# A change to a kernel

A Trainium2 kernel in Tile for eight cores. Each change is traced through the code before it is run; then its result is given, and at the end why.

## The inputs

From the reference program:

~~~python
D_MODEL = 2048
BATCH = 1
SEQ = 256
DEPTH = 2
GRID_W = 64
CTX_LEN = 256
N_MIXERS = 2
MIXER_MLA = 0
MIXER_FOURIER = 1
N_MLA_LAYERS = (DEPTH + 1) // 2
N_FNO_LAYERS = DEPTH // 2
N_HEADS = 16
Q_LORA = 512
KV_LORA = 512
QK_NOPE = 128
QK_ROPE = 64
V_DIM = 128
ROPE_BASE = 10000.0
Q_BLOCK = 128
SM_SCALE = (QK_NOPE + QK_ROPE) ** -0.5
FNO_GROUPS = 8
FNO_GROUP_DIM = D_MODEL // FNO_GROUPS
D_FF = 5632
CONV_W = 3
NORM_EPS = 1e-6
N_MOD = 6
kernel_name = "hybrid_mla_fnet_convffn_dit"
_drawn_inputs = setup_float32
def setup_float32(seed: int = 0) -> dict:
    key = jax.random.key(0)
    ks = jax.random.split(key, 20)
    nrm = jax.random.normal
    f32 = jnp.float32
    D = D_MODEL
    return {
        "x": nrm(ks[0], (BATCH, SEQ, D), f32),
        "c": nrm(ks[1], (BATCH, D), f32),
        "ctx": nrm(ks[2], (BATCH, CTX_LEN, D), f32),
        "c_ctx": nrm(ks[3], (D,), f32),
        "ada_w": nrm(ks[4], (DEPTH, D, N_MOD * D), f32) * D ** -0.5,
        "ada_b": nrm(ks[5], (DEPTH, N_MOD * D), f32) * 0.02,
        "norm1_g": 1.0 + 0.02 * nrm(ks[6], (DEPTH, D), f32),
        "norm2_g": 1.0 + 0.02 * nrm(ks[7], (DEPTH, D), f32),
        "mla_w_dqkv": nrm(ks[8], (N_MLA_LAYERS, D, Q_LORA + KV_LORA + QK_ROPE), f32) * D ** -0.5,
        "mla_q_norm_g": 1.0 + 0.02 * nrm(ks[9], (N_MLA_LAYERS, Q_LORA), f32),
        "mla_kv_norm_g": 1.0 + 0.02 * nrm(ks[10], (N_MLA_LAYERS, KV_LORA), f32),
        "mla_w_uq": nrm(ks[11], (N_MLA_LAYERS, Q_LORA, N_HEADS * (QK_NOPE + QK_ROPE)), f32) * Q_LORA ** -0.5,
        "mla_w_ukv": nrm(ks[12], (N_MLA_LAYERS, KV_LORA, N_HEADS * (QK_NOPE + V_DIM)), f32) * KV_LORA ** -0.5,
        "mla_w_o": nrm(ks[13], (N_MLA_LAYERS, N_HEADS * V_DIM, D), f32) * (N_HEADS * V_DIM) ** -0.5,
        "fno_w": nrm(ks[14], (N_FNO_LAYERS, D, D), f32) * D ** -0.5,
        "ffn_w_up": nrm(ks[15], (DEPTH, D, 2 * D_FF), f32) * D ** -0.5,
        "ffn_conv_w": nrm(ks[16], (DEPTH, CONV_W, 2 * D_FF), f32) * CONV_W ** -0.5,
        "ffn_conv_b": nrm(ks[17], (DEPTH, 2 * D_FF), f32) * 0.02,
        "ffn_w_down": nrm(ks[18], (DEPTH, D_FF, D), f32) * D_FF ** -0.5,
        "final_norm_g": 1.0 + 0.02 * nrm(ks[19], (D,), f32),
    }
def setup_float32(seed=0):
    import zlib
    import numpy as np
    out = dict(_drawn_inputs(seed))
    spreads = {}
    factors = {'norm1_g': 6.941,
     'norm2_g': 2.841,
     'mla_q_norm_g': 8.0,
     'mla_kv_norm_g': 8.0,
     'ffn_conv_b': 3.589,
     'final_norm_g': 2.922}
    for name, (base, spread) in spreads.items():
        noise = np.random.default_rng([zlib.crc32(name.encode()), seed]).standard_normal(out[name].shape)
        drawn = base * np.exp(spread * noise) if base else spread * noise
        out[name] = __import__('jax').numpy.asarray(drawn.astype(out[name].dtype))
    for name, factor in factors.items():
        out[name] = (out[name] * factor).astype(out[name].dtype)
    return out
def setup_inputs():
    return {k: jnp.asarray(v).astype(jnp.bfloat16) for k, v in setup_float32(0).items()}
~~~

## The kernel

This version passes the check below. Parts that the changes do not touch are left out, as marked.

~~~python
import numpy as np
import ml_dtypes
import concourse.bass as bass
import concourse.tile as tile
from concourse import mybir
BF = mybir.dt.bfloat16
F32 = mybir.dt.float32
F16 = mybir.dt.float16
ALU = mybir.AluOpType
ACTF = mybir.ActivationFunctionType
AX = mybir.AxisListType
DEP = mybir.DependencyInfo(mybir.DependencyClass.Sync, mybir.DependencyReason.DATA)
G8 = [list(range(8))]
A8 = ("core_a", "core_b", "hbm")
D = 2048
EPS = 1e-6
DFF = 5632
FF = DFF // 8
# ... lines 19 to 34 left out
def _tables():
    n = np.arange(256)
    rows, cols = n // 64, n % 64
# ... lines 38 to 45 left out
    for base in (0, 32, 64, 96):
# ... lines 47 to 49 left out
    rotT = rot.T
    ident = np.eye(128)
    early = np.concatenate([ident, rotT], 1)
    trig = np.concatenate([cos, sin], 1)
    th = 2 * np.pi * ((n[:, None] * n[None, :]) % 256) / 256.0
    C, S = np.cos(th) / 16.0, np.sin(th) / 16.0
    cs_d = np.concatenate([C, S], 1).reshape(2, 128, 512).transpose(1, 0, 2).reshape(128, 1024)
    cs_n = np.concatenate([C, -S], 1).reshape(2, 128, 512).transpose(1, 0, 2).reshape(128, 1024)
    late = np.concatenate([cs_d, cs_n], 1)
    bf = ml_dtypes.bfloat16
    return early.astype(np.float32).astype(bf), trig.astype(np.float16), late.astype(np.float32).astype(bf)
class _K:
    def __init__(self, tc, ins, outs):
        self.tc, self.nc, self.ins, self.outs = tc, tc.nc, ins, outs
        self.loads = []
        self.ncoll = 0
    def load(self, out, in_):
# ... lines 67 to 71 left out
        for prev, m in reversed(self.loads):
            tot += m
            if tot > CAP:
                self.tc.add_manual_dep(i.ins, prev.ins.name, DEP, reason="window")
# ... lines 76 to 78 left out
    def coll(self, outs, sems):
        self.ncoll += 1
        return self.tc.collective(replica_groups=G8, shared_outs=outs, sems=sems)
    def run(self):
        tc, nc, ins = self.tc, self.nc, self.ins
        early_np, trig_np, late_np = _tables()
        early_d = nc.inline_tensor(early_np, name="early_tab")
        trig_d = nc.inline_tensor(trig_np, name="trig_tab")
        late_d = nc.inline_tensor(late_np, name="late_tab")
        import contextlib
        with contextlib.ExitStack() as st:
            P = lambda name, bufs=1: st.enter_context(tc.sbuf_pool(name=name, bufs=bufs))
            self.cp = P("const")
            self.wp = P("weights")
# ... lines 93 to 99 stand in the diff
        return self.psm.tile(list(shape), dt, name="smt", tag="smt", bufs=2)
    def rsq(self, out, in_, eps, lnk, name, shape):
        t = self.cp.tile(shape, F32, name=name)
        self.nc.scalar.activation(t[:], in_, ACTF.Ln, bias=eps)
        self.nc.scalar.activation(out[:], t[:], ACTF.Exp, scale=-0.5, bias=lnk)
    def body(self, early_d, trig_d, late_d):
        tc, nc, ins = self.tc, self.nc, self.ins
        cp, wp, tp = self.cp, self.wp, self.tp
# ... lines 108 to 138 stand in the diff
            src = ins["ada_w"][l, :, m * 2048 : (m + 1) * 2048][:, bass.ds(pid * 256, 256)]
            src = src.rearrange("(k p) n -> p k n", p=128)
            for q in range(4):
                self.load(w[:, q * 4 : q * 4 + 4, :], src[:, q * 4 : q * 4 + 4, :])
            ada[l, m] = w
        load_ada(0, 1)
        load_ada(0, 0)
        wdq = wp.tile([128, 2, 1152], BF, name="wdq")
# ... lines 147 to 150 left out
        wuq = wp.tile([128, 4, 384], BF, name="wuq")
# ... lines 152 to 155 left out
        wukv = wp.tile([128, 4, 512], BF, name="wukv")
        ksrc = ins["mla_w_ukv"].rearrange("o (t p) n -> p (o t) n", p=128)
        for q in range(2):
            self.load(wukv[:, q * 2 : q * 2 + 2, :], ksrc[:, q * 2 : q * 2 + 2, :])
        trig_o = T_([128, 2, 32], F16, "trig_o")
# ... lines 161 to 181 stand in the diff
        def load_upA(l):
            src = ins["ffn_w_up"][l]
            w = wp.tile([128, 16, 768], BF, name="upA", tag="upA", bufs=1)
            for q in range(8):
                for h in range(2):
                    s = src[q * 256 : (q + 1) * 256, h * DFF : (h + 1) * DFF][:, bass.ds(pid * FF, 384)]
                    self.load(w[:, q * 2 : q * 2 + 2, h * 384 : (h + 1) * 384], s.rearrange("(t p) n -> p t n", p=128))
            up[l, 0] = w
        def load_upB(l):
            src = ins["ffn_w_up"][l]
            w = wp.tile([128, 16, 640], BF, name="upB", tag="upB", bufs=1)
            for q in range(8):
                s = src[q * 256 : (q + 1) * 256, 0:DFF][:, bass.ds(pid * FF + 384, 320)]
                self.load(w[:, q * 2 : q * 2 + 2, 0:320], s.rearrange("(t p) n -> p t n", p=128))
                if q % 2:
                    sq = src[(q - 1) * 256 : (q + 1) * 256, DFF : 2 * DFF]
                    s = sq[:, bass.ds(pid * FF + 384, 256)]
                    self.load(w[:, q * 2 - 2 : q * 2 + 2, 384:640], s.rearrange("(t p) n -> p t n", p=128))
                    s = sq[:, bass.ds(pid * FF + 640, 64)]
                    self.load(w[:, q * 2 - 2 : q * 2 + 2, 320:384], s.rearrange("(t p) n -> p t n", p=128))
            up[l, 1] = w
        def load_dn(l):
            src = ins["ffn_w_down"][l]
            ws = []
            for jj in range(3):
                w = wp.tile([128, 2, 2048], BF, name="dnw", tag=f"dnw{jj}", bufs=1)
# ... lines 208 to 215 left out
        ones = T_([128, 128], BF, "ones")
        V.memset(ones[:], 1.0)
        epsD = T_([128, 4], F32, "epsD")
        V.memset(epsD[:, 3:4], float(np.log(512 ** 0.5)))
        V.memset(epsD[:, 1:2], 512 * EPS)
        mhalf = T_([128, 4], F32, "mhalf")
# ... lines 222 to 277 stand in the diff
        def gemv(l, m, both=False, out=None):
            w = ada[l, m]
            n = 2 if both else 1
            ps = self.sm([128, 2, 2])
# ... lines 282 to 293 left out
        def gvec(l, m, g, name, both=False, k=float(D) ** 0.5):
            o = mods[l, m]
            r = T_([128, 2, 2], F32, name)
            gs = T_([128, 2], F32, name + "s")
            V.tensor_scalar(gs[:], g, k, None, ALU.mult)
            for t in range(2):
# ... lines 300 to 419 stand in the diff
        t2 = tp.tile([128, 256], F32, name="t2", bufs=1)
        V.tensor_tensor(t1[:], qr[:], cosT, ALU.mult)
        V.tensor_tensor(t2[:], rot_ps[:], sinT, ALU.mult)
# ... lines 423 to 432 stand in the diff
        blocks = [(h, qt) for h in range(2) for qt in range(2)]
        pTs = [T_([128, 4, 256], BF, f"pTt{h}", f"pT{h}") for h in range(2)]
        pss, nms, ps_, dgs = {}, {}, {}, {}
        def scores(b):
            h, qt = b
# ... lines 438 to 442 left out
        def soft1(b):
            mx = tp.tile([128, 1], F32, name="mx", bufs=4)
            V.tensor_reduce(mx[:], pss[b][:], AX.X, ALU.max)
            nm = tp.tile([128, 1], F32, name="nm", bufs=4)
            V.tensor_scalar(nm[:], mx[:], -SM, None, ALU.mult)
            p = tp.tile([128, 512], BF, name="p", bufs=4)
            su = tp.tile([128, 1], F32, name="su", bufs=4)
            A.activation(p[:], pss[b][:], ACTF.Exp, bias=nm[:], scale=SM, accum_out=su[:])
            ps_[b], nms[b] = p, su
        def soft2(b):
            ri = tp.tile([128, 1], F32, name="ri", bufs=4)
            V.reciprocal(ri[:], nms[b][:])
            dg = tp.tile([128, 128], BF, name="dg", bufs=4)
            V.tensor_scalar(dg[:], ident, ri[:], None, ALU.mult)
            dgs[b] = dg
        def soft3(b):
            h, qt = b
            pt = self.mm([128, 4, 128])
            for kt in range(4):
                T.matmul(pt[:, kt, :], ps_[b][:, kt * 128 : (kt + 1) * 128], dgs[b][:], start=True, stop=True)
# ... lines 463 to 468 stand in the diff
                kt = kp * 2 + k2
# ... lines 470 to 491 stand in the diff
                A.copy(om[h][:], ops[:])
                inc = cc.remote_dma_broadcast_einops(oall[h][:], om[h][:], remote_sem=cc.sems[h],
                                                     repeat="R p f -> S p R f")
# ... lines 495 to 500 stand in the diff
        V.tensor_copy(cvv[:], cvp[:])
        def cw_(l, k, ct):
            if ct == 10:
                i = 60 + l * 3 + k
            else:
                i = ((ct % 2) * 6 + l * 3 + k) * 5 + ct // 2
            return cvv[:, i : i + 1]
        def cb_(l, ct):
            i = 86 + l if ct == 10 else 66 + ((ct % 2) * 2 + l) * 5 + ct // 2
            return cvv[:, i : i + 1]
        csum = {}
        for l in range(2):
            s = T_([128, 11], F32, f"csum{l}")
            for h in range(2):
                a = cvv[:, (h * 6 + l * 3) * 5 : (h * 6 + l * 3 + 3) * 5].rearrange("p (k j) -> p j k", k=3)
# ... lines 516 to 535 stand in the diff
                             start=t == 0, stop=t == 1)
            return ps
        def rstd_tok(view, name):
            tot = T_([128, 2], F32, name + "t")
            V.tensor_reduce(tot[:], view.rearrange("p r s -> p s r"), AX.X, ALU.add)
            r = T_([128, 2], F32, name)
            tote = T_([128, 2], F32, name + "e")
# ... lines 543 to 571 stand in the diff
                if t == 0:
                    ups[ct] = self.mm([128, 257])
                g, o = (0, (ct % 2) * 384 + (ct // 2) * 128) if ct < 6 else (1, (0, 384, 128, 512, 256)[ct - 6])
                for r in range(8):
                    T.matmul(ups[ct][:], up[l, g][:, 2 * r + t, o : o + 128], rcv[t][:, r, 0:257],
# ... lines 577 to 589 stand in the diff
                bb = tp.tile([128, 1], F32, name="bb", bufs=3)
                V.scalar_tensor_tensor(bb[:], ps[:, 256:257], csum[l][:, ct : ct + 1], cb_(l, ct), ALU.mult, ALU.add)
                a0 = tp.tile([128, 256], F32, name="a0", bufs=2)
                A.activation(a0[:], vt_[:, 1:257], ACTF.Identity, scale=cw_(l, 1, ct), bias=bb[:])
                a1 = tp.tile([128, 256], F32, name="a1", bufs=2)
# ... lines 595 to 609 left out
            with self.coll([y[:] for y in yr], 2) as cc:
                for t in range(2):
                    for s2 in range(4):
                        ps = self.mm([128, 2, 256])
                        for q in range(2):
                            s = s2 * 2 + q
                            f0 = s * 256 + t * 128
                            for j in range(6):
                                n = 128 if j < 5 else 64
                                T.matmul(ps[:, q, :], Wd[j // 2][0:n, j % 2, f0 : f0 + 128], act[0:n, j, :],
                                         start=j == 0, stop=j == 5)
# ... lines 621 to 628 stand in the diff
                ps = self.mm([128, 256])
                for r in range(8):
# ... lines 631 to 674 stand in the diff
            for t in range(2):
                ps = self.mm([128, 256])
                for s in range(2):
                    T.matmul(ps[:], ab[:, s, t * 128 : (t + 1) * 128], csn[:, s, 0:256], start=s == 0, stop=False)
                    T.matmul(ps[:], ab[:, s, 256 + t * 128 : 256 + (t + 1) * 128], csn[:, s, 256:512],
                             start=False, stop=False)
                for k in range(2):
                    T.matmul(ps[:, 0:1], csd[:, k, t * 128 : (t + 1) * 128], shf[:, k : k + 1],
                             start=False, stop=k == 1)
                A.copy(fm[t][:], ps[:])
                inc = cc.remote_dma_broadcast_einops(fall[t][:], fm[t][:], remote_sem=cc.sems[t],
# ... lines 686 to 707 stand in the diff
                tps = self.mm([128, 256], BF)
                for t in range(2):
                    T.transpose(tps[:, t * 128 : (t + 1) * 128], xg[:, t, s * 128 : (s + 1) * 128], ident)
                (A.copy if s else V.tensor_copy)(fp[s][:], tps[:])
                inc = cc.remote_dma_broadcast_einops(fr[s][:], fp[s][:], remote_sem=cc.sems[s], repeat="R p f -> S p R f")
            cc.wait_inc(cc.sems[2], i0, acquire=[fsr[:]])
            for s in range(2):
                cc.wait_inc(cc.sems[s], inc, acquire=[fr[s][:]])
# ... lines 716 to 728 left out
~~~

## The check

Each version is built for the chip and then run in the instruction-level simulator with its race detector on. The run must end, and the outputs must be finite and agree with the reference within bounds. A version can fail by a data race, a semaphore race, a deadlock, NaN or inf, wrong values, a read of memory that it has not written, or a refusal by the build. The simulator fills memory that was never written with NaN and refuses most reads of bytes that still belong to an earlier tile. Tile gives a tile its slot at its first write; tiles of one tag take their slots in the order in which the code first writes them, while other ready work may be reordered; a deadlock over slots is found when the kernel is built.

## Change 1, to the kernel above

~~~diff
--- before.py
+++ after.py
@@ -93,7 +93,9 @@
             self.tp = P("work", 2)
             self.psp = st.enter_context(tc.psum_pool(name="ps", bufs=6))
             self.psm = st.enter_context(tc.psum_pool(name="psm", bufs=1))
-            self.body(early_d, trig_d, late_d)
+            ET = mybir.EngineType
+            with tc.manual_schedule(engines={ET.PE, ET.Activation, ET.DVE, ET.Pool, ET.SP}):
+                self.body(early_d, trig_d, late_d)
     def mm(self, shape=(128, 512), dt=F32):
         return self.psp.tile(list(shape), dt, name="mm", tag="mm")
     def sm(self, shape, dt=F32):
@@ -108,31 +110,31 @@
         V, A, T, PL = nc.vector, nc.scalar, nc.tensor, nc.gpsimd
         T_ = lambda shape, dt, name, tag=None: cp.tile(list(shape), dt, name=name, tag=tag or name)
         pid = nc.sync.partition_id()
-        gpid = PL.partition_id()
+        xtok = T_([128, 2, 2, 256], BF, "xtok")
+        for g, nm in ((1, "x"), (0, "ctx")):
+            A.dma_start(out=xtok[:, g, :, :], in_=ins[nm].rearrange("o (s p) f -> p (o s) f", p=128))
         early = T_([128, 256], BF, "early")
         trig = T_([128, 512], F16, "trig")
-        A.dma_start(out=early[:], in_=early_d[:, :])
         ident, rotT = early[:, 0:128], early[:, 128:256]
         cosT, sinT = trig[:, 0:256], trig[:, 256:512]
+        PL.dma_start(out=early[:], in_=early_d[:, :])
         rc_ = T_([32, 128], BF, "rows_c")
         A.dma_start(out=rc_[0:16, :], in_=ins["c"].rearrange("o (k p) -> (o k) p", p=128))
         A.dma_start(out=rc_[16:32, :], in_=ins["c_ctx"].rearrange("(k p) -> k p", p=128))
-        xtok = T_([128, 2, 2, 256], BF, "xtok")
-        A.dma_start(out=xtok[:, 1, :, :], in_=ins["x"].rearrange("o (s p) f -> p (o s) f", p=128))
-        A.dma_start(out=xtok[:, 0, :, :], in_=ins["ctx"].rearrange("o (s p) f -> p (o s) f", p=128))
+        gpid = PL.partition_id()
         rows = T_([42, 128], BF, "rows")
+        adab = ins["ada_b"].rearrange("l (m f) -> (l m) f", f=2048)
+        for t in range(2):
+            PL.dma_start(out=rows[18 + 12 * t : 30 + 12 * t, :],
+                         in_=adab[:, t * 128 : t * 128 + 1920][:, bass.ds(gpid * 256, 128)])
         A.dma_start(out=rows[0:4, :], in_=ins["norm1_g"].rearrange("l (t p) -> (l t) p", p=128))
         A.dma_start(out=rows[4:8, :], in_=ins["norm2_g"].rearrange("l (t p) -> (l t) p", p=128))
         A.dma_start(out=rows[8:10, :], in_=ins["final_norm_g"].rearrange("(t p) -> t p", p=128))
         A.dma_start(out=rows[10:14, :], in_=ins["mla_q_norm_g"].rearrange("l (t p) -> (l t) p", p=128))
         A.dma_start(out=rows[14:18, :], in_=ins["mla_kv_norm_g"].rearrange("l (t p) -> (l t) p", p=128))
-        adab = ins["ada_b"].rearrange("l (m f) -> (l m) f", f=2048)
-        for t in range(2):
-            PL.dma_start(out=rows[18 + 12 * t : 30 + 12 * t, :],
-                         in_=adab[:, t * 128 : t * 128 + 1920][:, bass.ds(gpid * 256, 128)])
-        L1 = 448
-        pl = wp.tile([128, 8, L1], F16, name="pl1", tag="dnw0", bufs=1)
-        rc1 = wp.tile([128, 8, L1], F16, name="rc1", tag="dnw1", bufs=1)
+        pls = [wp.tile([128, 8, 192 + 64 * i], F16, name=f"pl{i}", tag=f"dnw{i}", bufs=1) for i in range(2)]
+        rc1 = [wp.tile([128, 8, 192 + 64 * i], F16, name=f"rc1{i}", tag="dnw2" if i else "late", bufs=1) for i in range(2)]
+        G = {}
         ada = {}
         def load_ada(l, m):
             w = wp.tile([128, 16, 256], BF, name="adaw", tag="adaw", bufs=3)
@@ -161,21 +163,11 @@
         nc.sync.dma_start(out=trig[:], in_=trig_d[:, :])
         for i in range(2):
             nc.sync.dma_start(out=trig_o[:, i, :], in_=trig_d[:, i * 256 : (i + 1) * 256][:, bass.ds(pid * 32, 32)])
-        cvr = T_([88, 128], BF, "cvr")
-        cw = ins["ffn_conv_w"].rearrange("l k n -> (l k) n")
-        cb = ins["ffn_conv_b"]
-        for (src, n, base, tb) in ((cw, 6, 0, 60), (cb, 2, 66, 86)):
-            for h in range(2):
-                for a in range(n):
-                    s = src[a : a + 1, h * DFF : (h + 1) * DFF][:, bass.ds(pid * FF, 640)]
-                    r0 = base + (h * n + a) * 5
-                    nc.sync.dma_start(out=cvr[r0 : r0 + 5, :], in_=s.rearrange("o (j p) -> (o j) p", p=128))
-                s = src[:, h * DFF : (h + 1) * DFF][:, bass.ds(pid * FF + 640, 64)]
-                nc.sync.dma_start(out=cvr[tb : tb + n, h * 64 : h * 64 + 64], in_=s)
         def load_col(w, src):
             for q in range(4):
                 self.load(w[:, q * 4 : q * 4 + 4, :], src[:, q * 4 : q * 4 + 4, :])
         load_ada(0, 2)
+        load_ada(0, 4)
         wo = wp.tile([128, 16, 256], BF, name="wo", tag="wo", bufs=1)
         load_col(wo, ins["mla_w_o"].rearrange("o (t p) n -> p (o t) n", p=128))
         up, dn = {}, {}
@@ -222,56 +214,34 @@
         V.memset(mhalf[:], -0.5)
         ones32 = T_([128, 128], F32, "ones32")
         PL.memset(ones32[:], 1.0)
+        qrz = {}
+        for h in range(2):
+            qrz[h] = T_([128, 256], F16, f"qrz{h}")
+            PL.memset(qrz[h][:], 0.0)
+        V.memset(epsD[:, 0:1], EPS)
+        dum = T_([128, 4], F32, "dum")
+        sst = T_([128, 4], F32, "sst")
+        xsq = T_([128, 4, 256], BF, "xsq", "pT0")
+        ssp = T_([128, 8], BF, "ssp")
+        ssx = T_([128, 8, 8], BF, "ssx")
+        for i in (2, 3, 0, 1):
+            A.activation(xsq[:, i, :], xtok[:, i // 2, i % 2, :], ACTF.Square, accum_out=sst[:, i : i + 1])
         cps = self.sm([128, 32], BF)
         T.transpose(cps[:], rc_[:, :], ident[0:32, 0:32])
         cs = T_([128, 16, 2], F16, "cs")
         A.activation(cs[:].rearrange("p k v -> p v k"), cps[:].rearrange("p (v k) -> p v k", v=2), ACTF.Silu)
-        dum = T_([128, 4], F32, "dum")
         A.activation(dum[:, 0:1], epsD[:, 1:2], ACTF.Ln)
         A.activation(dum[:, 1:2], epsD[:, 1:2], ACTF.Exp)
-        xT = T_([128, 2, 512], BF, "xT")
-        xps = self.mm([128, 2, 512], BF)
-        for g in range(2):
-            for s in range(2):
-                for t in range(2):
-                    T.transpose(xps[:, t, g * 256 + s * 128 : g * 256 + (s + 1) * 128],
-                                xtok[:, g, s, t * 128 : (t + 1) * 128], ident)
-        sst = T_([128, 4], F32, "sst")
-        xsq = T_([128, 4, 256], BF, "xsq", "pT0")
-        for i in range(4):
-            A.activation(xsq[:, i, :], xtok[:, i // 2, i % 2, :], ACTF.Square, accum_out=sst[:, i : i + 1])
-        ssp = T_([128, 8], BF, "ssp")
         V.tensor_copy(ssp[:, 0:4], sst[:])
         V.tensor_tensor(ssp[:, 4:8], sst[:], ssp[:, 0:4], ALU.subtract)
-        ssx = T_([128, 8, 8], BF, "ssx")
         with self.coll([ssx[:]], 1) as cc:
             inc = cc.remote_dma_broadcast_einops(ssx[:], ssp[:], remote_sem=cc.sems[0], repeat="R p f -> S p R f")
             cc.wait_inc(cc.sems[0], inc, acquire=[ssx[:]])
-        V.tensor_copy(xT[:], xps[:])
         vec = T_([128, 42], F32, "vec")
-        vps = self.sm([128, 42], BF)
-        T.transpose(vps[:], rows[:, :], ident[0:42, 0:42])
-        V.tensor_copy(vec[:], vps[:])
         n1g = lambda l: vec[:, 2 * l : 2 + 2 * l]
         n2g = lambda l: vec[:, 4 + 2 * l : 6 + 2 * l]
         adabv = vec[:, 18:42].rearrange("p (t l m) -> p l m t", t=2, l=2)
         gg = T_([128, 4, 3], F32, "gg")
-        for g in range(3):
-            base = 10 if g == 0 else 14
-            V.tensor_copy(gg[:, :, g], vec[:, base : base + 4])
-        sstot = T_([128, 4], F32, "sstot")
-        V.tensor_reduce(sstot[:], ssx[:].rearrange("p r (v s) -> p s r v", v=2), AX.XY, ALU.add)
-        V.tensor_scalar(sstot[:], sstot[:], 1.0 / D, EPS, ALU.mult, ALU.add)
-        r1t = T_([128, 4], F32, "r1t")
-        PL.tensor_tensor(r1t[:], sstot[:], mhalf[:], ALU.pow)
-        dg1 = T_([128, 4, 128], F32, "dg1", "x1")
-        for i in range(4):
-            V.tensor_scalar(dg1[:, i, :], ident, r1t[:, i : i + 1], None, ALU.mult)
-        r1p = self.mm()
-        T.matmul(r1p[:], ones32[:], dg1[:].rearrange("p s f -> p (s f)"), start=True, stop=True)
-        xr = T_([128, 2, 512], F16, "xr", "pT1")
-        for t in range(2):
-            V.tensor_tensor(xr[:, t, :], xT[:, t, :], r1p[:], ALU.mult)
         v_kv = lambda ap: ap.rearrange("p (g r i) -> p r g i", g=2, r=8)
         v_x = lambda ap: ap.rearrange("p (r i) -> p r i", r=8)
         mods = {}
@@ -300,120 +270,159 @@
                 n = 2 if both else 1
                 V.tensor_scalar(r[:, t, 0:n], o[:, t, 0:n], 1.0, gs[:, t : t + 1], ALU.add, ALU.mult)
             return r
+        vps = self.sm([128, 42], BF)
+        T.transpose(vps[:], rows[:, :], ident[0:42, 0:42])
+        V.tensor_copy(vec[:], vps[:])
+        for g in range(3):
+            base = 10 if g == 0 else 14
+            V.tensor_copy(gg[:, :, g], vec[:, base : base + 4])
         sc1 = gemv(0, 1, both=True)
         G1 = gvec(0, 1, n1g(0), "G1", both=True, k=1.0)
+        xT = T_([128, 2, 256], BF, "xT")
+        xps = self.mm([128, 2, 256], BF)
+        for s in range(2):
+            for t in range(2):
+                T.transpose(xps[:, t, s * 128 : (s + 1) * 128], xtok[:, 1, s, t * 128 : (t + 1) * 128], ident)
+        V.tensor_copy(xT[:], xps[:])
+        sstot = T_([128, 4], F32, "sstot")
+        V.tensor_reduce(sstot[:], ssx[:].rearrange("p r (v s) -> p s r v", v=2), AX.XY, ALU.add)
+        r1l = T_([128, 4], F32, "r1l")
+        r1t = T_([128, 4], F32, "r1t")
+        A.activation(r1l[:], sstot[:], ACTF.Ln, scale=1.0 / D, bias=epsD[:, 0:1])
+        A.activation(r1t[:], r1l[:], ACTF.Exp, scale=-0.5)
+        xn = T_([128, 4, 256], F16, "xn", "pT1")
+        for i in range(4):
+            src = xtok[:, i // 2, i % 2, :]
+            if i % 2:
+                A.activation(xn[:, i, :], src, ACTF.Copy, scale=r1t[:, i : i + 1])
+            else:
+                V.tensor_scalar(xn[:, i, :], src, r1t[:, i : i + 1], None, ALU.mult)
         sh1 = gemv(0, 0, both=True)
         hs = T_([128, 2, 512], F16, "hs")
         for t in range(2):
-            V.tensor_scalar(hs[:, t, 256:512], xr[:, t, 256:512], G1[:, t, 0:1], sh1[:, t, 0:1], ALU.mult, ALU.add)
-            A.activation(hs[:, t, 0:256], xr[:, t, 0:256], ACTF.Identity, scale=G1[:, t, 1:2], bias=sh1[:, t, 1:2])
-        v_main = lambda j: pl[:, :, j * 96 : (j + 1) * 96]
-        for jj in range(2):
-            ps = self.mm([128, 2, 256])
-            for j2 in range(2):
-                j = jj * 2 + j2
-                for t in range(2):
-                    T.matmul(ps[:, j2, :], wdq[:, t, j * 128 : (j + 1) * 128], hs[:, t, 256:512],
-                             start=t == 0, stop=t == 1)
-            for j2 in range(2):
-                j = jj * 2 + j2
-                (V.tensor_copy if j2 else A.copy)(pl[:, :, j * 96 : j * 96 + 32], v_x(ps[:, j2, :]))
-        for j in range(5):
-            ps = self.mm()
-            for t in range(2):
-                if j < 4:
-                    lt = wdq[:, t, 512 + j * 128 : 640 + j * 128]
-                else:
-                    lt = wdq[:, t, 1024:1152]
-                T.matmul(ps[:], lt, hs[:, t, :], start=t == 0, stop=t == 1)
-            if j < 4:
-                dst = pl[:, :, j * 96 + 32 : (j + 1) * 96]
-            else:
-                dst = pl[:, :, 384:448]
-            (V.tensor_copy if j % 2 else A.copy)(dst.rearrange("p r (g i) -> p r g i", g=2), v_kv(ps[:]))
-        with self.coll([rc1[:]], 1) as cc:
-            inc = cc.remote_dma_broadcast_einops(rc1[:], pl[:], remote_sem=cc.sems[0],
-                                                 rearrange="R p S f -> S p R f")
-            cc.wait_inc(cc.sems[0], inc, acquire=[rc1[:]])
-        load_ada(0, 4)
+            xp = self.mm()
+            for i in range(4):
+                T.matmul(xp[:, i * 128 : (i + 1) * 128], xn[:, i, t * 128 : (t + 1) * 128], ident, start=True, stop=True)
+            V.tensor_scalar(hs[:, t, 256:512], xp[:, 256:512], G1[:, t, 0:1], sh1[:, t, 0:1], ALU.mult, ALU.add)
+            A.activation(hs[:, t, 0:256], xp[:, 0:256], ACTF.Identity, scale=G1[:, t, 1:2], bias=sh1[:, t, 1:2])
+        with self.coll([r[:] for r in rc1], 2) as cc:
+            for i in range(2):
+                pl = pls[i]
+                ps = self.mm([128, 2, 256])
+                for j2 in range(2):
+                    j = 2 * i + j2
+                    for t in range(2):
+                        T.matmul(ps[:, j2, :], wdq[:, t, j * 128 : (j + 1) * 128], hs[:, t, 256:512],
+                                 start=t == 0, stop=t == 1)
+                for j2 in range(2):
+                    (V.tensor_copy if j2 else A.copy)(pl[:, :, j2 * 96 : j2 * 96 + 32], v_x(ps[:, j2, :]))
+                for j2 in range(2 + i):
+                    ps = self.mm()
+                    c0 = 512 + (2 * i + j2) * 128
+                    for t in range(2):
+                        T.matmul(ps[:], wdq[:, t, c0 : c0 + 128], hs[:, t, :], start=t == 0, stop=t == 1)
+                    dst = pl[:, :, j2 * 96 + 32 : (j2 + 1) * 96] if j2 < 2 else pl[:, :, 192:256]
+                    dst = dst.rearrange("p r (g i) -> p r g i", g=2)
+                    V.tensor_copy(dst[:, :, 0, :], v_kv(ps[:])[:, :, 0, :])
+                    A.copy(dst[:, :, 1, :], v_kv(ps[:])[:, :, 1, :])
+                inc = cc.remote_dma_broadcast_einops(rc1[i][:], pl[:], remote_sem=cc.sems[i],
+                                                     rearrange="R p S f -> S p R f")
+                if i == 0:
+                    inc0 = inc
+            cc.wait_inc(cc.sems[0], inc0, acquire=[rc1[0][:]])
+            cc.wait_inc(cc.sems[1], inc, acquire=[rc1[1][:]])
         load_ada(0, 3)
         load_upA(0)
+        load_ada(0, 5)
+        load_ada(1, 1)
         load_upB(0)
         load_dn(0)
-        load_ada(0, 5)
-        load_ada(1, 1)
         load_ada(1, 0)
-        late = wp.tile([128, 2048], BF, name="late")
+        late = wp.tile([128, 2048], BF, name="late", tag="late", bufs=1)
         for q in range(2):
             self.load(late[:, q * 1024 : (q + 1) * 1024], late_d[:, q * 1024 : (q + 1) * 1024])
         load_ada(1, 2)
+        load_ada(1, 4)
         fno = wp.tile([128, 16, 256], BF, name="fno", tag="wo", bufs=1)
         load_col(fno, ins["fno_w"].rearrange("o (t p) n -> p (o t) n", p=128))
-        load_ada(1, 4)
+        load_upA(1)
+        load_upB(1)
         load_ada(1, 3)
-        load_upA(1)
         load_ada(1, 5)
-        load_upB(1)
         load_dn(1)
-        psA = self.mm([128, 384])
-        for r in range(8):
-            T.matmul(psA[:], ident, rc1[:, r, 0:384], start=r == 0, stop=r == 7)
-        psB = self.mm([128, 2, 64])
-        for r in range(8):
-            T.matmul(psB[:, 0, :], ident, rc1[:, r, 384:448], start=r == 0, stop=r == 7)
-        csq = T_([128, 384], BF, "csq")
-        A.activation(csq[:], psA[:], ACTF.Square)
-        cg = T_([128, 12, 32], F16, "cg", "x2")
-        V.tensor_tensor(cg[:], psA[:].rearrange("p (a i) -> p a i", i=32),
-                        gg[:].rearrange("p j g -> p (j g)").unsqueeze(2).broadcast_to([128, 12, 32]), ALU.mult)
-        psC = self.mm([128, 96])
-        for j in range(4):
-            T.matmul(psC[:], ones[:], csq[:, j * 96 : (j + 1) * 96], start=j == 0, stop=j == 3)
-        m2 = T_([128, 448], F16, "m2")
-        r2 = T_([128, 96], F32, "r2")
-        self.rsq(r2, psC[:], epsD[:, 1:2], epsD[:, 3:4], "r2a", [128, 96])
-        krx = T_([128, 32], F16, "krx")
-        V.tensor_copy(krx[:], psB[:, 0, 32:64])
-        T.matmul(psB[:, 1, 0:32], rotT, krx[:], start=True, stop=True)
-        V.tensor_copy(m2[:, 384:416], psB[:, 0, 0:32])
-        t3 = T_([128, 2, 32], F32, "t3")
-        V.tensor_tensor(t3[:, 0, :], psB[:, 0, 32:64], trig_o[:, 0, :], ALU.mult)
-        V.tensor_tensor(t3[:, 1, :], psB[:, 1, 0:32], trig_o[:, 1, :], ALU.mult)
-        V.tensor_tensor(m2[:, 416:448], t3[:, 0, :], t3[:, 1, :], ALU.add)
-        V.tensor_tensor(m2[:, 0:384].rearrange("p (j f) -> p j f", j=4),
-                        cg[:].rearrange("p (j g) i -> p j (g i)", g=3),
-                        r2[:].unsqueeze(1).broadcast_to([128, 4, 96]), ALU.mult)
         rc2 = T_([128, 8, 448], F16, "rc2", "B0")
         with self.coll([rc2[:]], 1) as cc:
+            psA = self.mm([128, 384])
+            csq = T_([128, 384], BF, "csq")
+            cg = T_([128, 12, 32], F16, "cg", "x2")
+            psC = self.mm([128, 96])
+            for i in range(2):
+                hc = slice(i * 192, (i + 1) * 192)
+                for r in range(8):
+                    T.matmul(psA[:, hc], ident, rc1[i][:, r, 0:192], start=r == 0, stop=r == 7)
+            psB = self.mm([128, 2, 64])
+            for r in range(8):
+                T.matmul(psB[:, 0, :], ident, rc1[1][:, r, 192:256], start=r == 0, stop=r == 7)
+            for i in range(2):
+                hc = slice(i * 192, (i + 1) * 192)
+                A.activation(csq[:, hc], psA[:, hc], ACTF.Square)
+                V.tensor_tensor(cg[:, i * 6 : i * 6 + 6, :], psA[:, hc].rearrange("p (a i) -> p a i", i=32),
+                                gg[:, i * 2 : i * 2 + 2, :].rearrange("p j g -> p (j g)").unsqueeze(2).broadcast_to([128, 6, 32]),
+                                ALU.mult)
+            krx = T_([128, 32], F16, "krx")
+            V.tensor_copy(krx[:], psB[:, 0, 32:64])
+            for j in range(4):
+                T.matmul(psC[:], ones[:], csq[:, j * 96 : (j + 1) * 96], start=j == 0, stop=j == 3)
+            T.matmul(psB[:, 1, 0:32], rotT, krx[:], start=True, stop=True)
+            m2 = T_([128, 448], F16, "m2")
+            r2 = T_([128, 96], F32, "r2")
+            self.rsq(r2, psC[:], epsD[:, 1:2], epsD[:, 3:4], "r2a", [128, 96])
+            V.tensor_copy(m2[:, 384:416], psB[:, 0, 0:32])
+            t3 = T_([128, 2, 32], F32, "t3")
+            V.tensor_tensor(t3[:, 0, :], psB[:, 0, 32:64], trig_o[:, 0, :], ALU.mult)
+            V.tensor_tensor(t3[:, 1, :], psB[:, 1, 0:32], trig_o[:, 1, :], ALU.mult)
+            V.tensor_tensor(m2[:, 416:448], t3[:, 0, :], t3[:, 1, :], ALU.add)
+            V.tensor_tensor(m2[:, 0:384].rearrange("p (j f) -> p j f", j=4),
+                            cg[:].rearrange("p (j g) i -> p j (g i)", g=3),
+                            r2[:].unsqueeze(1).broadcast_to([128, 4, 96]), ALU.mult)
             inc = cc.remote_dma_broadcast_einops(rc2[:], m2[:], remote_sem=cc.sems[0], repeat="R p f -> S p R f")
             cc.wait_inc(cc.sems[0], inc, acquire=[rc2[:]])
         gemv(0, 2)
         gemv(0, 4)
         G2 = gvec(0, 4, n2g(0), "G2_0")
-        gemv(0, 3)
+        cvr = T_([88, 128], BF, "cvr")
+        cw = ins["ffn_conv_w"].rearrange("l k n -> (l k) n")
+        cb = ins["ffn_conv_b"]
+        for (src, n, base, tb) in ((cw, 6, 0, 60), (cb, 2, 66, 86)):
+            for h in range(2):
+                s = src[:, h * DFF : (h + 1) * DFF][:, bass.ds(gpid * FF, 640)]
+                r0 = base + h * n * 5
+                PL.dma_start(out=cvr[r0 : r0 + 5 * n, :].rearrange("(a j) p -> a j p", a=n),
+                             in_=s.rearrange("a (j p) -> a j p", p=128))
+                s = src[:, h * DFF : (h + 1) * DFF][:, bass.ds(gpid * FF + 640, 64)]
+                PL.dma_start(out=cvr[tb : tb + n, h * 64 : h * 64 + 64], in_=s)
         cq = lambda j: rc2[:, :, j * 96 : j * 96 + 32]
         ckv = lambda j: rc2[:, :, j * 96 + 32 : j * 96 + 96]
-        qn, kn, qrz = {}, {}, {}
+        qn, kn = {}, {}
         qr_ps = self.mm([128, 256])
         for j in range(4):
-            T.matmul(qr_ps[:], wuq[:, j, 256:384], cq(j),
-                     start=j == 0, stop=j == 3)
+            T.matmul(qr_ps[:], wuq[:, j, 256:384], cq(j), start=j == 0, stop=j == 3)
         qr = T_([128, 256], F16, "qr")
         A.copy(qr[:], qr_ps[:])
-        for h in range(2):
-            qrz[h] = T_([128, 256], F16, f"qrz{h}")
-            PL.memset(qrz[h][:], 0.0)
-        for h in range(2):
+        def qproj(h):
             ps = self.mm([128, 256])
             for j in range(4):
                 T.matmul(ps[:], wuq[:, j, h * 128 : (h + 1) * 128], cq(j), start=j == 0, stop=j == 3)
             qn[h] = T_([128, 256], F16, f"qn{h}")
             V.tensor_copy(qn[h][:], ps[:])
+        def kproj(h):
             ps = self.mm()
             for j in range(4):
                 T.matmul(ps[:], wukv[:, j, h * 256 : h * 256 + 128], ckv(j), start=j == 0, stop=j == 3)
             kn[h] = T_([128, 512], F16, f"kn{h}")
             A.copy(kn[h][:], ps[:])
+        qproj(0)
+        kproj(0)
         rot_ps = self.sm([128, 256])
         T.matmul(rot_ps[:], rotT, qr[:], start=True, stop=True)
         t1 = tp.tile([128, 256], F32, name="t1", bufs=1)
@@ -423,10 +432,12 @@
         for h in range(2):
             V.tensor_tensor(qrz[h][h * 64 : h * 64 + 64, :], t1[h * 64 : h * 64 + 64, :],
                             t2[h * 64 : h * 64 + 64, :], ALU.add)
+        qproj(1)
+        kproj(1)
         vt = T_([128, 4, 256], BF, "vt", "xtok")
         ckvc = T_([128, 4, 8, 64], F16, "ckvc", "S1")
         for j in range(4):
-            PL.tensor_copy(ckvc[:, j, :, :], ckv(j))
+            V.tensor_copy(ckvc[:, j, :, :], ckv(j))
         vr = lambda j: wukv[:, j, :].rearrange("p (h f) -> p h f", h=2)[:, :, 128:256]
         oall = [T_([128, 8, 256], BF, f"oall{h}", f"A{h}") for h in range(2)]
         om = [T_([128, 256], BF, f"om{h}") for h in range(2)]
@@ -463,6 +474,7 @@
             qs = slice(qt * 128, (qt + 1) * 128)
             V.tensor_copy(pTs[h][:, 0:2, qs], pt[:, 0:2, :])
             A.copy(pTs[h][:, 2:4, qs], pt[:, 2:4, :])
+        vps_ = {}
         def vproj(kp):
             ps = self.mm([128, 2, 256])
             for k2 in range(2):
@@ -470,22 +482,27 @@
                 for j in range(4):
                     T.matmul(ps[:, k2, :], ckvc[:, j, 2 * kt : 2 * kt + 2, :], vr(j),
                              start=j == 0, stop=j == 3)
-            A.copy(vt[:, kp * 2 : kp * 2 + 2, :], ps[:])
+            vps_[kp] = ps
+        def vcopy(kp):
+            A.copy(vt[:, kp * 2 : kp * 2 + 2, :], vps_[kp][:])
         with self.coll([o[:] for o in oall], 2) as cc:
             for b in blocks:
                 scores(b)
-                if b == (0, 1):
-                    vproj(0)
-                soft1(b)
-                if b == (0, 1):
-                    soft2((0, 0))
+            vproj(0)
+            vproj(1)
+            soft1((0, 0))
+            soft1((0, 1))
+            soft2((0, 0))
+            soft1((1, 0))
             soft2((0, 1))
-            vproj(1)
+            soft1((1, 1))
+            vcopy(0)
+            vcopy(1)
+            soft2((1, 0))
+            soft2((1, 1))
             for h in range(2):
                 for qt in range(2):
                     soft3((h, qt))
-                    if h == 0:
-                        soft2((1, qt))
                 ops = self.mm([128, 256])
                 for kt in range(4):
                     T.matmul(ops[:], vt[:, kt, h * 128 : (h + 1) * 128], pTs[h][:, kt, :], start=kt == 0, stop=kt == 3)
@@ -495,6 +512,7 @@
             for h in range(2):
                 cc.wait_inc(cc.sems[h], inc, acquire=[oall[h][:]])
         A.activation(dum[:, 2:3], epsD[:, 1:2], ACTF.Silu)
+        gemv(0, 3)
         cvv = T_([128, 88], F32, "cvv")
         cvp = self.sm([128, 88], BF)
         T.transpose(cvp[:], cvr[:, :], ident[0:88, 0:88])
@@ -516,20 +534,16 @@
                 V.tensor_reduce(s[:, h:10:2], a, AX.X, ALU.add)
             V.tensor_reduce(s[:, 10:11], cvv[:, 60 + l * 3 : 63 + l * 3], AX.X, ALU.add)
             csum[l] = s
-        def colproj(w, src, gate, res, out):
+        def colproj(w, src):
             pp = [self.mm([128, 256]) for _ in range(2)]
             for h in range(2):
                 for t in range(2):
                     for r in range(8):
                         T.matmul(pp[t][:], w[:, 2 * r + h, t * 128 : (t + 1) * 128], src[h][:, r, :],
                                  start=h == 0 and r == 0, stop=h == 1 and r == 7)
-            for t in range(2):
-                V.scalar_tensor_tensor(out[:, t, :], pp[t][:], gate[:, t, 0:1], res(t), ALU.mult, ALU.add)
-        def ssq_tok(x, name):
-            sq = tp.tile([128, 2, 256], BF, name="sqx", tag="sqx")
+            return pp
+        def ssq_tok(sq):
             ps = self.sm([128, 2])
-            for t in range(2):
-                A.activation(sq[:, t, :], x[:, t, :], ACTF.Square)
             for s in range(2):
                 for t in range(2):
                     T.matmul(ps[:, s : s + 1], sq[:, t, s * 128 : (s + 1) * 128], ones[:, 0:1],
@@ -543,29 +557,37 @@
             V.tensor_scalar(tote[:], tot[:], D * EPS, None, ALU.add)
             PL.tensor_tensor(r[:], tote[:], mhalf[:, 0:2], ALU.pow)
             return r
-        def ffn(l, x, Gm, shm, gate, out, hooks={}):
-            pay = [T_([128, 258 + 2 * t], BF, f"h2p{l}{t}", f"h2p{t}") for t in range(2)]
-            rcv = [T_([128, 8, 258 + 2 * t], BF, f"h2r{l}{t}", f"{'BA'[l]}{t}") for t in range(2)]
-            with self.coll([r[:] for r in rcv], 2) as cc:
+        pays = {}
+        def ffn_prep(l, shm):
+            pays[l] = [T_([128, 258], BF, f"h2p{l}{t}") for t in range(2)]
+            for t in range(2):
+                V.memset(pays[l][t][:, 257:258], 0.0)
+                V.tensor_copy(pays[l][t][:, 256:257], shm[:, t, 0:1])
+        def ffn(l, pp, g1, res, x, Gm, gate, out, gap1, gap2):
+            pay = pays[l]
+            rcv = [T_([128, 8, 258], BF, f"h2r{l}{t}", f"{'BA'[l]}{t}") for t in range(2)]
+            ssr_ = T_([128, 8, 2], BF, f"ssr{l}")
+            ssy = T_([128, 2], BF, f"ssy{l}")
+            sq = tp.tile([128, 2, 256], BF, name="sqx", tag="sqx")
+            with self.coll([r[:] for r in rcv] + [ssr_[:]], 3) as cc:
                 for t in range(2):
-                    PL.memset(pay[t][:, 257 + 2 * t : 258 + 2 * t], 0.0)
-                    V.tensor_copy(pay[t][:, 256:257], shm[:, t, 0:1])
+                    V.scalar_tensor_tensor(x[:, t, :], pp[t][:], g1[:, t, 0:1], res(t), ALU.mult, ALU.add)
                     V.tensor_scalar(pay[t][:, 0:256], x[:, t, :], Gm[:, t, 0:1], None, ALU.mult)
-                    if t == 1:
-                        ps = ssq_tok(x, f"ss{l}")
-                        V.tensor_copy(pay[1][:, 257:259], ps[:])
                     inc = cc.remote_dma_broadcast_einops(rcv[t][:], pay[t][:], remote_sem=cc.sems[t],
                                                          repeat="R p f -> S p R f")
+                    A.activation(sq[:, t, :], x[:, t, :], ACTF.Square)
+                ps = ssq_tok(sq)
+                V.tensor_copy(ssy[:], ps[:])
+                inc2 = cc.remote_dma_broadcast_einops(ssr_[:], ssy[:], remote_sem=cc.sems[2], repeat="R p f -> S p R f")
                 for t in range(2):
                     cc.wait_inc(cc.sems[t], inc, acquire=[rcv[t][:]])
-            rt = rstd_tok(rcv[1][:, :, 257:259], f"rf{l}")
+                cc.wait_inc(cc.sems[2], inc2, acquire=[ssr_[:]])
+            for f in gap1:
+                f()
+            rt = rstd_tok(ssr_[:], f"rf{l}")
             dgf = T_([128, 2, 128], F32, f"dgf{l}", "dgf")
             for s in range(2):
                 V.tensor_scalar(dgf[:, s, :], ident, rt[:, s : s + 1], None, ALU.mult)
-            rps = self.sm([128, 256])
-            T.matmul(rps[:], ones32[:], dgf[:].rearrange("p s f -> p (s f)"), start=True, stop=True)
-            rb = T_([128, 256], F32, f"rb{l}", "rb")
-            A.copy(rb[:], rps[:])
             act = T_([128, 6, 256], BF, f"act{l}", "act")
             sv, ups = {}, {}
             def up_mm(ct, t):
@@ -577,13 +599,17 @@
                              start=t == 0 and r == 0, stop=t == 1 and r == 7)
             for ct in range(4):
                 up_mm(ct, 0)
+            up_mm(0, 1)
+            rps = self.sm([128, 256])
+            T.matmul(rps[:], ones32[:], dgf[:].rearrange("p s f -> p (s f)"), start=True, stop=True)
+            rb = T_([128, 256], F32, f"rb{l}", "rb")
+            A.copy(rb[:], rps[:])
             for ct in range(11):
                 if ct >= 4:
                     up_mm(ct, 0)
-                up_mm(ct, 1)
+                if ct:
+                    up_mm(ct, 1)
                 ps = ups[ct]
-                for f in hooks.get(ct, ()):
-                    f()
                 vt_ = tp.tile([128, 258], F32, name="vt_", bufs=2)
                 V.tensor_tensor(vt_[:, 1:257], ps[:, 0:256], rb[:], ALU.mult)
                 V.tensor_scalar(vt_[:, 0:258:257], ps[:, 256:257].broadcast_to([128, 2]), -1.0, None, ALU.mult)
@@ -621,8 +647,8 @@
                         (V.tensor_copy if s2 % 2 else A.copy)(yp[t][:, s2 * 2 : s2 * 2 + 2, :], ps[:])
                     inc = cc.remote_dma_broadcast_einops(yr[t][:], yp[t][:], remote_sem=cc.sems[t],
                                                          rearrange="R p S f -> S p R f")
-                    for f in hooks.get(20 + t, ()):
-                        f()
+                for f in gap2:
+                    f()
                 for t in range(2):
                     cc.wait_inc(cc.sems[t], inc, acquire=[yr[t][:]])
             for t in range(2):
@@ -631,44 +657,49 @@
                     T.matmul(ps[:], ident, yr[t][:, r, :], start=r == 0, stop=r == 7)
                 V.scalar_tensor_tensor(out[:, t, :], ps[:], gate[:, t, 0:1], x[:, t, :], ALU.mult, ALU.add)
         x1 = T_([128, 2, 256], F32, "x1")
-        colproj(wo, oall, mods[0, 2], lambda t: xT[:, t, 256:512], x1)
         x2 = T_([128, 2, 256], F32, "x2")
-        G = {}
         def mod1(m, g=None):
             def f():
                 gemv(1, m)
                 if g is not None:
                     G[m] = gvec(1, m, g, f"G{m}b")
             return f
+        ffn_prep(0, mods[0, 3])
         gemv5 = T_([128, 2, 2], F32, "mod05")
-        ffn(0, x1, G2, mods[0, 3], gemv5, x2, {
-            6: [lambda: gemv(0, 5, out=gemv5)], 7: [mod1(1, n1g(1))], 9: [mod1(0)], 10: [mod1(2)],
-            20: [mod1(4, n2g(1))], 21: [mod1(3)]})
-        G1b, G2b = G[1], G[4]
+        pp = colproj(wo, oall)
+        ffn(0, pp, mods[0, 2], lambda t: xT[:, t, :], x1, G2, gemv5, x2,
+            [lambda: gemv(0, 5, out=gemv5), mod1(1, n1g(1))], [mod1(0), mod1(2)])
+        G1b = G[1]
         sspay = T_([128, 2], BF, "sspay")
         ssr = T_([128, 8, 2], BF, "ssr")
-        ps = ssq_tok(x2, "ssf")
-        V.tensor_copy(sspay[:], ps[:])
+        hf = T_([128, 2, 256], BF, "hf", "dgf")
+        shf = T_([128, 2], BF, "shf")
+        sqf = tp.tile([128, 2, 256], BF, name="sqx", tag="sqx")
+        V.tensor_scalar(shf[:], mods[1, 0][:, :, 0], 16.0, None, ALU.mult)
         with self.coll([ssr[:]], 1) as cc:
+            for t in range(2):
+                A.activation(sqf[:, t, :], x2[:, t, :], ACTF.Square)
+                V.tensor_scalar(hf[:, t, :], x2[:, t, :], G1b[:, t, 0:1], None, ALU.mult)
+            ps = ssq_tok(sqf)
+            V.tensor_copy(sspay[:], ps[:])
             inc = cc.remote_dma_broadcast_einops(ssr[:], sspay[:], remote_sem=cc.sems[0], repeat="R p f -> S p R f")
             cc.wait_inc(cc.sems[0], inc, acquire=[ssr[:]])
-        hf = T_([128, 2, 256], BF, "hf", "dgf")
-        for t in range(2):
-            V.tensor_scalar(hf[:, t, :], x2[:, t, :], G1b[:, t, 0:1], None, ALU.mult)
-        shf = T_([128, 2], BF, "shf")
-        V.tensor_scalar(shf[:], mods[1, 0][:, :, 0], 16.0, None, ALU.mult)
         csd = late[:, 0:1024].rearrange("p (t n) -> p t n", t=2)
         csn = late[:, 1024:2048].rearrange("p (t n) -> p t n", t=2)
+        dps = []
+        for s in range(2):
+            ps = self.mm()
+            for t in range(2):
+                T.matmul(ps[:], hf[:, t, s * 128 : (s + 1) * 128], csd[:, t, :], start=t == 0, stop=t == 1)
+            dps.append(ps)
+        mod1(4, n2g(1))()
         rtf = rstd_tok(ssr[:], "rtf")
         ab = T_([128, 2, 512], BF, "ab", "hs")
         for s in range(2):
-            ps = self.mm()
-            for t in range(2):
-                T.matmul(ps[:], hf[:, t, s * 128 : (s + 1) * 128], csd[:, t, :], start=t == 0, stop=t == 1)
             if s:
-                V.tensor_scalar(ab[:, s, :], ps[:], rtf[:, s : s + 1], None, ALU.mult)
+                V.tensor_scalar(ab[:, s, :], dps[s][:], rtf[:, s : s + 1], None, ALU.mult)
             else:
-                A.activation(ab[:, s, :], ps[:], ACTF.Copy, scale=rtf[:, s : s + 1])
+                A.activation(ab[:, s, :], dps[s][:], ACTF.Copy, scale=rtf[:, s : s + 1])
         fm = [T_([128, 256], BF, f"fm{t}") for t in range(2)]
         fall = [T_([128, 8, 256], BF, f"fall{t}", f"B{t}") for t in range(2)]
         with self.coll([f[:] for f in fall], 2) as cc:
@@ -686,22 +717,27 @@
                                                      repeat="R p f -> S p R f")
             for t in range(2):
                 cc.wait_inc(cc.sems[t], inc, acquire=[fall[t][:]])
+        mod1(3)()
+        ffn_prep(1, mods[1, 3])
         x3 = T_([128, 2, 256], F32, "x3", "x1")
-        colproj(fno, fall, mods[1, 2], lambda t: x2[:, t, :], x3)
-        gemv(1, 5)
         x4 = T_([128, 2, 256], F32, "x4", "x2")
-        ffn(1, x3, G2b, mods[1, 3], mods[1, 5], x4)
+        pp = colproj(fno, fall)
+        mod15 = T_([128, 2, 2], F32, "mod15")
+        ffn(1, pp, mods[1, 2], lambda t: x2[:, t, :], x3, G[4], mod15, x4,
+            [lambda: gemv(1, 5, out=mod15)], [])
         fg = T_([128, 2], F32, "fg")
         V.tensor_scalar(fg[:], vec[:, 8:10], float(D) ** 0.5, None, ALU.mult)
         xg = T_([128, 2, 256], BF, "xg")
+        sqf = tp.tile([128, 2, 256], BF, name="sqx", tag="sqx")
         for t in range(2):
+            A.activation(sqf[:, t, :], x4[:, t, :], ACTF.Square)
             V.tensor_scalar(xg[:, t, :], x4[:, t, :], fg[:, t : t + 1], None, ALU.mult)
         fsp = T_([128, 2], BF, "fsp")
         fsr = T_([128, 8, 2], BF, "fsr")
         fp = [T_([128, 256], BF, f"fpay{s}") for s in range(2)]
         fr = [wp.tile([128, 8, 256], BF, name=f"frcv{s}", tag=f"dnw{1 + s}", bufs=1) for s in range(2)]
         with self.coll([fsr[:]] + [f[:] for f in fr], 3) as cc:
-            ps = ssq_tok(x4, "sse")
+            ps = ssq_tok(sqf)
             V.tensor_copy(fsp[:], ps[:])
             i0 = cc.remote_dma_broadcast_einops(fsr[:], fsp[:], remote_sem=cc.sems[2], repeat="R p f -> S p R f")
             for s in range(2):
~~~

### Trace

1. Hunks in order.
 - `manual_schedule` wraps `body` for PE, Activation, DVE, Pool and SP.
 - Start: the `xtok`, `early`, `rows` loads move. `pl`/`rc1` split into `pls` (tags dnw0, dnw1) and `rc1` (tags late, dnw2); `G` is created.
 - SP stream: the `cvr` loads leave; `load_ada(0, 4)` goes before `wo`.
 - Statistics: `qrz` memsets move up; `r1t` comes from Ln/Exp; `xT` holds x only; `xn` is new.
 - Projections: `hs` comes from `xp`; two sends; `ada`/`up` loads are reordered; `psA` is filled in halves; `cvr` goes to Pool with merged DMAs.
 - Attention: all scores and both `vproj` come before softmax.
 - `colproj`, `ssq_tok`, `ffn` are re-cut: payload 258 wide, third semaphore, `gap1`/`gap2`.
 - Fourier and final parts follow that shape.

2. Does fixed order deadlock over `adaw`, 3 slots? Load order is 01, 00, 02, 04, 03, 05, 11, 10, 12, 14, 13, 15. `gemv` order is 01, 00, 02, 04, 03, 05, 11, 10, 12, 14, 13, 15. Load n waits for use n-3: 04 for `gemv(0,1)`, 05 for `gemv(0,2)`, 12 for `gemv(0,5)` in `gap1`, 13 for `gemv(1,0)` in `gap2`, 15 for `gemv(1,2)`. The lists agree.

3. Can a blocked SP load hold back something its releaser needs? The printed sources use `pid` from `nc.sync`, which points to SP. The load at 04 needs `gemv(0,1)`, fed by earlier loads and by ACT/Pool DMAs. The load of 05 waits until after `rc2`; `wdq`, `wuq`, `wukv`, `wo`, `upA(0)` are ahead of it. `ada(1,0)` waits for `gemv(0,3)` after attention, which uses neither `upB` nor `dn`. `ada(1,2)` waits for `gap1`, which precedes the first `up_mm`. `fno` waits for `colproj(wo)`; `late`, 12 and 14 are ahead of `fno`, and `upA(1)` waits only for ffn 0. No cycle appears.

4. Shared tags. late: `rc1[0]` is 8·192·2 = 3072 bytes, `late` 4096; `rc1[0]` is last read in the `psA` loop, which needs no `late`. dnw2: `rc1[1]` is 4096 bytes and is read before `dn(0)` is needed. xtok: `vt` is 2048 bytes, as `xtok`; `xtok` is last read by `xn` and the `xT` transposes, before `vcopy`. pT1 holds `xn`, 2048 bytes, then `pTs[1]`. `cg` is consumed by `m2` before `x2` exists.

5. PSUM slots, tag mm, 6. Attention takes 4 scores, then `vproj(0)` and `vproj(1)`: exactly 6. The seventh, `pt` of `soft3((0,0))`, needs `pss[(0,0)]` free. Its readers are the DVE max and ACT Exp of `soft1((0,0))`, first on their queues after the `ckvc` and `kn` copies. On DVE, `soft2((0,0))` waits for `su` from Exp(0,0), whose `nm` is already issued; Exp(1,0) needs `nm`, written after that `soft2`, while ACT has only Exp(0,1) ahead. Neither queue waits on its own future. `ckvc` is copied on DVE before any softmax, so `vproj` can run.

6. ffn: `pp` takes 2 and the two `scalar_tensor_tensor` lines free them. Four `ups` are then opened and a fifth at ct = 4, each after ct - 4 was handled. `rps` now follows `up_mm(0, 1)`; its `dgf` needs the Pool `pow`, behind the waits, and the `gap1` DVE work, whose matmuls precede `up_mm` on PE. Tag smt has 2 slots and each printed user is drained by the next DVE or ACT line.

7. Bank bits. `psA`: group 0 ends (r = 7) before group 1's `start` clears the bank's bits; the Trainium skill says the bits and not the data are cleared, so columns 0:192 stand. `xp`: four single matmuls, no accumulation. `psB[:, 1, 0:32]` starts after `psB[:, 0, :]` stopped.

8. Arithmetic of the split. i = 0: c0 = 512, 640. i = 1: c0 = 768, 896, 1024, the last going to `pl[:, :, 192:256]`. `csq` and `cg` cover 192 columns per half, two blocks of 96. `m2` keeps 448 columns, so `cq`/`ckv` still fit.

9. Norm. `sst` column i = 2g + s; `ssx` is summed over r and v; `r1t` = (ss/D + EPS)^-1/2, with `epsD[:, 0:1]` set by `V.memset` earlier. Tokens are on partitions, so `r1t[:, i : i + 1]` is the right scalar. `xp[:, i*128 ...]` is xn transposed, ctx at 0:256, x at 256:512, as `hs` reads it. `G1` uses k = 1.0, matching the mean form.

10. Semaphores. `rc1` sends differ in size, and `inc0` and `inc` are kept apart. In ffn both payloads are 258 wide, so one `inc` suits sems 0 and 1; `inc2` serves sems[2]. All sends precede waits.

11. Names and unwritten bytes. `pays` columns 0:256, 256 and 257 are all written before sending. `mods[0,3]`, `G[4]`, `mods[1,3]`, `mod15` and `gemv5` are written before their readers in code. The `res` of ffn 0 reads `xT[:, t, :]`, now the x part. The body of `gemv` with `out` is left out.

12. `cvr`. Rows 0:60, 60:66, 66:86, 86:88 are all named. The destination `cvr[r0 : r0 + 5 * n, :].rearrange("(a j) p -> a j p", a=n)` has a stepping 5 partitions and j stepping one partition in a later dim. The source's a step, 2·DFF, cannot merge with j. The Trainium skill warns that such an SBUF-side DMA pattern builds and runs, but on the chip the later step stays inside the partition's row. Read so, only rows r0 + 5a would receive data, and the transpose of `cvr` would read unwritten rows. This stays open: the check is a simulator, and the skill does not say whether it follows the flat indexing or the chip's. Flat indexing gives row r0 + 5a + j, identical to the removed per-row loop.

13. Weighing. Order, slots, semaphores and values all close. The riskiest new access is the merged `cvr` DMA. No printed line closes it: in flat indexing its rows equal the old ones, and under the chip's reading the `cvr` transpose would read unwritten rows. Since such a pattern builds, and the bounds lie inside `cvr`, a pass is forecast by a narrow margin, with that read as the main alternative.

Verdict before the run: it passes the check (chance of passing: 57 in 100).

### Result

The version read memory that it had not written, or went out of bounds.

~~~text
concourse.bass_interp.WorkerFailure: Worker process crashed during simulation: 1 (exit code 1), 2 (exit code 1), 4 (exit code 1)
Worker 1 raised ValueError: cvr_651: access pattern [[640, 6], [1, 640]] at element offset 0, with 2-byte elements, spans bytes [0, 1280) of each partition, counted from the tensor's first byte there, but the tensor's bytes there are [0, 256). On trn2 a run past the end does not wrap into the next partition: it lands on whatever is allocated after the tensor in the same one. Keep the access inside the tensor, or allocate one tensor that covers the whole range
(The other workers' errors are in this exception's `raised`, and on stderr.)
~~~

## Trying a fix

Step 12 found this fault: in `cvr_651`, `[640, 6]` is `a` with 5 · 128 elements per step, and `[1, 640]` is `j` folded into `p`, so 1280 bytes meet a 256-byte row. Each `a` needs its own DMA, with five plain partitions in dim 0.

~~~diff
--- before.py
+++ after.py
@@ -396,8 +396,8 @@
         for (src, n, base, tb) in ((cw, 6, 0, 60), (cb, 2, 66, 86)):
             for h in range(2):
-                s = src[:, h * DFF : (h + 1) * DFF][:, bass.ds(gpid * FF, 640)]
-                r0 = base + h * n * 5
-                PL.dma_start(out=cvr[r0 : r0 + 5 * n, :].rearrange("(a j) p -> a j p", a=n),
-                             in_=s.rearrange("a (j p) -> a j p", p=128))
+                for a in range(n):
+                    s = src[a : a + 1, h * DFF : (h + 1) * DFF][:, bass.ds(gpid * FF, 640)]
+                    r0 = base + (h * n + a) * 5
+                    PL.dma_start(out=cvr[r0 : r0 + 5, :], in_=s.rearrange("o (j p) -> (o j) p", p=128))
                 s = src[:, h * DFF : (h + 1) * DFF][:, bass.ds(gpid * FF + 640, 64)]
                 PL.dma_start(out=cvr[tb : tb + n, h * 64 : h * 64 + 64], in_=s)
~~~

Each destination is now five whole rows of `cvr`, 256 bytes per partition, and the 16 DMAs cover rows 0:60 and 66:86 once; the four tail DMAs fill the rest. They stay on Pool with `gpid`. Pool gains 12 DMAs and their address registers, a small risk. The larger one is a second fault later in the re-cut attention or `ffn`, since the run stopped at `cvr`. The build has already passed its slot check, so a pass is likelier. Chance of passing: 77 in 100.

The patched version passed the check.

The run confirms the fault and the patched rows for the simulator; the patched version was not run on a chip. The patch cures the fault and keeps the loads on Pool with `gpid`. It gives up the merge: 16 main DMAs stand where change 1 had 4. "Each `a` needs its own DMA" is stricter than the rule: what a DMA may not do here is step partitions in a dim after dim 0, and one DMA per `a` is one way to avoid that.

## Why change 1 failed

What decides the case is that only dim 0 of an SBUF-side DMA pattern chooses the partition, which the Trainium skill's page on DMA gives as measured on trn2. Before the change each main load wrote `cvr[r0 : r0 + 5, :]`, whole rows with the partitions in dim 0 alone.

A chip would be harmed as well (not run): by the skill such a pattern builds, runs and puts the data in unrelated SBUF bytes, and rows such as 1 to 4 of `cvr` would stay unwritten before the transpose.

The trace in hindsight. Step 12 reached the right line and the right rule, then left it open with "the skill does not say whether it follows the flat indexing or the chip's". The skill states the chip's reading as measured, and under that reading the check would fail the version, so a failure was the better forecast. Step 13 relied on "the bounds lie inside `cvr`", which holds for flat indexing alone.

Step 12 also pictured rows r0 + 5a receiving data and the transpose reading the rest. The run stopped earlier, at the DMA's own span.

Step 10 gave a false reason: "both payloads are 258 wide, so one `inc` suits sems 0 and 1". Each sender of a push adds 2 to the receiver's semaphore, 16 in all, whatever the payload's width; the starting kernel, which passed, sent 258 and 260 columns and waited with one `inc`. The conclusion of that step stands, and so does step 2 on the order of the `adaw` loads. Step 6 says that each printed user of tag smt is drained by the next DVE or ACT line; for `rot_ps` the next DVE line computes `t1` from `qr`, and `rot_ps` is read by the line after it, for `t2`. That does not change the slot count.

To carry over. When several row-wise DMAs into SBUF are merged with a rearrange, write out the destination's [step, count] pairs: only dim 0 may step partitions, and each later run must fit inside one partition's row of the tensor. A destination walked through a DGE shape register is exempt from the first part.
